# A change to a kernel

A Trainium2 kernel in raw Bass. Each change is traced through the code before it is run; then its result is given, and at the end why.

## The inputs

From the reference program:

~~~python
D_MODEL = 2048
BATCH = 1
SEQ = 256
DEPTH = 2
DEC_BATCH = 8
DEC_SEQ = 1
PAST_LEN = 2048
PAGE_SIZE = 128
N_EVEN = (DEPTH + 1) // 2
N_ODD = DEPTH // 2
HEAD_DIM = 128
H_A = D_MODEL // (2 * HEAD_DIM)
DK_A = HEAD_DIM
DV_A = HEAD_DIM
H_B = D_MODEL // (2 * HEAD_DIM)
DH_B = HEAD_DIM
MOBA_BLOCK = 256
MOBA_TOPK = 3
MOBA_QCHUNK = 16
ROT_DIM = DH_B // 4
ROPE_THETA = 500000.0
H_C = 8
DK_C = D_MODEL // H_C
DV_C = D_MODEL // H_C
RET_THETA = 10000.0
SCAN_CHUNK = 64
D_FF = 256 * ((8 * D_MODEL // 3 + 255) // 256)
CONV_W = 3
EPS = 1e-6
A_W = H_A * DK_A
B_W = H_B * DH_B
EVEN_IN = 4 * A_W + 3 * B_W
ODD_IN = 2 * H_C * DK_C + 2 * H_C * DV_C
PAGES_PER_BLOCK = MOBA_BLOCK // PAGE_SIZE
kernel_name = 'hgrn2_moba_retention_convffn_step'
_drawn_inputs = setup_inputs
def setup_inputs(seed: int = 0) -> dict:
    key = jax.random.key(seed)
    ks = jax.random.split(key, 24)
    f32 = jnp.float32
    n_pages = PAST_LEN // PAGE_SIZE
    used = DEC_BATCH * n_pages
    n_pool = used + max(1, used // 4)
    def nrm(k, shape, s):
        return jax.random.normal(k, shape, f32) * s
    perm = jax.random.permutation(ks[0], n_pool)
    page_table = perm[:used].reshape(DEC_BATCH, n_pages).astype(jnp.int32)
    return {
        'x_prompt': nrm(ks[1], (BATCH, SEQ, D_MODEL), 1.0),
        'x_sample': nrm(ks[2], (DEC_BATCH, DEC_SEQ, D_MODEL), 1.0),
        'cache_k': nrm(ks[3], (N_EVEN, n_pool, PAGE_SIZE, H_B, DH_B), 1.0),
        'cache_v': nrm(ks[4], (N_EVEN, n_pool, PAGE_SIZE, H_B, DH_B), 1.0),
        'page_table': page_table,
        'state_hgrn': nrm(ks[5], (N_EVEN, DEC_BATCH, H_A, DK_A, DV_A), 0.5),
        'state_ret': nrm(ks[6], (N_ODD, DEC_BATCH, H_C, DK_C, DV_C), 1.0),
        'state_conv': nrm(ks[7], (DEPTH, DEC_BATCH, CONV_W - 1, D_FF), 1.0),
        'norm_mix': 1.0 + nrm(ks[8], (DEPTH, D_MODEL), 0.05),
        'norm_ffn': 1.0 + nrm(ks[9], (DEPTH, D_MODEL), 0.05),
        'norm_final': 1.0 + nrm(ks[10], (D_MODEL,), 0.05),
        'w_in_even': nrm(ks[11], (N_EVEN, D_MODEL, EVEN_IN), D_MODEL ** -0.5),
        'w_out_even': nrm(ks[12], (N_EVEN, A_W + B_W, D_MODEL), (A_W + B_W) ** -0.5),
        'gn_hgrn': 1.0 + nrm(ks[13], (N_EVEN, A_W), 0.05),
        'lb_hgrn': nrm(ks[14], (N_EVEN, A_W), 0.5),
        'w_in_odd': nrm(ks[15], (N_ODD, D_MODEL, ODD_IN), D_MODEL ** -0.5),
        'w_out_odd': nrm(ks[16], (N_ODD, H_C * DV_C, D_MODEL), (H_C * DV_C) ** -0.5),
        'gn_ret': 1.0 + nrm(ks[17], (N_ODD, H_C * DV_C), 0.05),
        'w_ffn_in': nrm(ks[18], (DEPTH, D_MODEL, 2 * D_FF), D_MODEL ** -0.5),
        'conv_w': nrm(ks[19], (DEPTH, CONV_W, D_FF), CONV_W ** -0.5),
        'conv_b': nrm(ks[20], (DEPTH, D_FF), 0.01),
        'w_ffn_out': nrm(ks[21], (DEPTH, D_FF, D_MODEL), D_FF ** -0.5),
    }
def setup_inputs(seed=0):
    import zlib
    import numpy as np
    out = dict(_drawn_inputs(seed))
    spreads = {}
    factors = {'conv_b': 7.269}
    for name, (base, spread) in spreads.items():
        noise = np.random.default_rng([zlib.crc32(name.encode()), seed]).standard_normal(out[name].shape)
        drawn = base * np.exp(spread * noise) if base else spread * noise
        out[name] = jnp.asarray(drawn.astype(out[name].dtype))
    for name, factor in factors.items():
        out[name] = (out[name] * factor).astype(out[name].dtype)
    return out
~~~

## The kernel

This version passes the check below. Parts that the changes do not touch are left out, as marked.

~~~python
from contextlib import ExitStack
import numpy as np
import concourse.bass as bass
from concourse import mybir
F32 = mybir.dt.float32
F32R = mybir.dt.float32r
I32 = mybir.dt.int32
ALU = mybir.AluOpType
ACT = mybir.ActivationFunctionType
AX_X = mybir.AxisListType.X
P = 128
SEQ, DEC = 256, 8
TOK = SEQ + DEC
# ... lines 14 to 16 left out
HEADS = 8
# ... lines 18 to 39 left out
Z_QB, Z_KB, Z_VB, Z_QA, Z_FA, Z_IA, Z_GA = (HEADS * n for n in range(7))
ZE = 7 * HEADS
# ... lines 42 to 44 left out
class Steps:
    def __init__(self, sem, names):
        self.sem, self.names, self.K = sem, list(names), len(names)
        self.index = {n: k + 1 for k, n in enumerate(self.names)}
        assert len(self.index) == self.K
        self.next = 0
    def start(self, engine):
        engine.sem_inc(self.sem, 1)
    def one(self, name):
        assert self.names[self.next % self.K] == name, (self.names[self.next % self.K], name)
        self.next += 1
        return 1
    def at(self, name, turn=0):
        return turn * self.K + (1 + self.index[name])
    def before(self, turn):
        return turn * self.K + 1
class Phase:
    def __init__(self, kind, weights, first, tiles, ktu, src, t0):
        self.kind, self.w, self.first, self.n, self.ktu, self.src, self.t0 = kind, weights, first, tiles, ktu, src, t0
# ... lines 64 to 66 left out
def hybrid_step(nc, x_in, vecs, conv_state, w_even_in, w_even_out, w_odd_in, w_odd_out, w_f0_in, w_f0_o0, w_f0_o1,
# ... lines 68 to 71 left out
    with ctx:
        def sb(name, shape, dt=F32, stack=ctx):
            return stack.enter_context(nc.sbuf_tensor(name, shape, dt))
        def sem(name):
            return ctx.enter_context(nc.semaphore(name))
# ... lines 77 to 114 left out
        with ExitStack() as part:
            def se(name, shape, dt=F32):
                return sb(name, shape, dt, part)
            ze = se("ze", [P, ZE, TOK])
# ... lines 119 to 122 left out
            ropeb = se("ropeb", [32, 2, TOK])
            rt = se("rt", [32, 2, TOK])
            perm = se("perm", [32, 32])
# ... lines 126 to 216 left out
        def add(kind, w, first, tiles, ktu, src):
            phases.append(Phase(kind, w, first, tiles, ktu, src, phases[-1].end() if phases else 0))
            return phases[-1]
        E_IN = add("z_even", w_even_in, 0, ZE, 4, hA)
# ... lines 221 to 246 left out
        NV = Steps(sem("norm_vector"), ["lo", "sum"])
        NA = Steps(sem("norm_scalar"), ["square", "hi"])
        IV = Steps(sem("root_vector"), ["var", "n1", "n2", "rstd"])
        IA = Steps(sem("root_scalar"), ["ln", "rough"])
        FV = Steps(sem("ffn_vector"), ["a_prompt", "c1", "c2", "c3", "u_prompt", "u_sample", "hid_lo"])
        FA = Steps(sem("ffn_scalar"), ["history", "new_p", "new_s", "silu", "hid_hi"])
        y_ready, y_stored = sem("y_ready"), sem("y_stored")
        ab_cleared = sem("ab_cleared")
# ... lines 255 to 260 stand in the diff
        k_used, s_saved = sem("k_used"), sem("s_saved")
        kv_stored = sem("kv_stored")
        BV = Steps(sem("attn_vector"), ["masked", "max0", "max1", "negmax", "recip", "p0", "p1", "o_lo"])
        BA = Steps(sem("attn_scalar"), ["exp0", "exp1", "v_rows", "pT", "o_hi"])
        BP = Steps(sem("attn_tensor"), ["scores", "v_turned", "p_turned", "o"])
        GV = Steps(sem("hgrn_gates_vector"),
                   ["ls", "mxf", "cum", "c", "dk"] + [f"d{l}{s}" for l in range(LEVELS) for s in "lr"] + ["qe"])
        GA = Steps(sem("hgrn_gates_scalar"), ["abs", "exp", "ln", "ka", "fg", "dke", "levels"])
        gates_squashed = sem("gates_squashed")
        HV = Steps(sem("hgrn_vector"),
                   ["qdec", "vm", "qm"] + [f"{w}{c}" for c in range(2) for w in ("pra", "prb", "fold_a", "fold_b", "att")] + [ "s1", "s2", "s3", "s4"] + [f"sn{b}" for b in range(DEC)] + ["var", "n1", "n2", "rstd", "og", "gated", "o_lo"])
        HA = Steps(sem("hgrn_scalar"),
                   ["v_rows", "k_rows", "kv8", "ebl", "eb", "so8", "o_p", "o_s", "square", "lnv", "rough", "o_hi"])
        HP = Steps(sem("hgrn_tensor"),
# ... lines 275 to 278 left out
        SV = Steps(sem("sel_vector"), SVn)
        SA = Steps(sem("sel_scalar"), ["own", "G", "exp", "oexp"])
        SP_ = Steps(sem("sel_tensor"), ["own", "gates", "mxT", "mxb", "den"])
# ... lines 282 to 284 left out
        TV = Steps(sem("tail_vector"), ["pv", "sum", "lo"])
        TA = Steps(sem("tail_scalar"), ["hi"])
        QV = Steps(sem("ret_vector"),
# ... lines 288 to 290 left out
        QA = Steps(sem("ret_scalar"), ["silu", "v_rows", "kv0", "kv1", "kv2", "kv3", "o_p", "sfin", "ro0", "ro1", "ro2", "ro3", "o_s", "square", "lnv", "rough", "o_hi"])
        QP = Steps(sem("ret_tensor"), ["v_turned", "att", "k_turned", "t8", "o", "sfin", "kv0_0", "kv0_1", "kv0_2", "kv0_3",
# ... lines 293 to 295 left out
        XV, NFA = Steps(sem("final_sum"), ["sum"]), sem("final_square")
# ... lines 297 to 311 left out
        def _(sp):
# ... lines 313 to 315 left out
            def hgrn_states():
                sp.wait_ge(lo_done, 4 * ZE)
                for h in range(HEADS):
# ... lines 319 to 322 left out
                    sp.wait_ge(HV.sem, HV.at("s4", h))
# ... lines 324 to 337 left out
            def load_pair(p, i):
                for half in range(4):
                    n = p.ktu * P
                    row = i * 2 + (p.first + half // 2)
                    if not (isinstance(i, int) and p is phases[0] and i == 0):
                        row = row if isinstance(i, int) else sp.snap(row)
                        sp.wait_ge(lo_done, i * 8 + (p.u0 + 2 * half + 2 - SLOTS))
# ... lines 345 to 347 left out
                    sp.dma_start(raw[:, 2 * half:2 * half + 2, 0:n], src).then_inc(raw_landed[half], 16)
# ... lines 349 to 361 left out
        def _(pe):
            mm, tr = nc.tensor.matmul, nc.tensor.transpose
            for steps in (BP, HP, SP_, QP):
                steps.start(pe)
            def stream_tile(p, i, j, last_k=None):
                bank = st[j][:, 0:TOK]
                if not (isinstance(i, int) and p.t0 + 2 * i + j < 2):
                    pe.wait_ge(tile_free, 2 * i + (p.t0 + j - 1))
                for k in range(4):
                    pe.wait_ge(lo_done, 8 * i + (p.u0 + 4 * j + k + 1))
                    for q in range(p.ktu):
                        kt, c = k * p.ktu + q, slice(q * P, (q + 1) * P)
                        hi, lo = whi[:, 4 * j + k, c], wlo[:, 4 * j + k, c]
                        first, last = kt == 0, kt == 4 * p.ktu - 1
                        if p is E_IN and isinstance(i, int) and i == 0 and j == 0:
                            pe.wait_ge(first_lo, kt + 1)
                        if last_k is not None and last:
                            pe.wait_ge(NV.sem, NV.at("lo", MT * last_k - 1))
                        mm(bank, hi, p.src[0][:, kt, :], start=first, stop=False)
                        mm(bank, hi, p.src[1][:, kt, :], start=False, stop=False)
                        ins = mm(bank, lo, p.src[0][:, kt, :], start=False, stop=last)
                    ins.then_inc(unit_used, 1)
            def stream(p, a, b):
                with pe.Fori(a, b) as i:
                    for j in range(2):
                        stream_tile(p, i, j)
            def norm_sum(n):
                if n < 4:
                    pe.wait_ge(NV.sem, NV.before(MT * n))
                    pe.wait_ge(NA.sem, NA.before(MT * n))
                else:
                    pe.wait_ge(XV.sem, XV.before(MT))
                mm(m[5][:, 0:TOK], ones[:, :], acc[:, :], start=True, stop=True).then_inc(norm_summed, 1)
            def stream_under_norm(p, n):
                pe.wait_ge(NV.sem, NV.before(MT * n - 1))
                pe.wait_ge(NA.sem, NA.before(MT * n - 1))
                stream_tile(p, 0, 0, last_k=n)
# ... lines 399 to 411 stand in the diff
                q_, k_ = ze[:, Z_QB + h, :], ze[:, Z_KB + h, :]
                mm(st[1][:, 0:P], q_[:, 0:P], k_[:, 0:P], start=True, stop=False, skip_group_check=True)
                mm(st[1][:, P:384], q_[:, P:SEQ], k_[:, 0:SEQ], start=False, stop=True, skip_group_check=True)\
                    .then_inc(BP.sem, BP.one("scores"))
            def attention_values(h):
                pe.wait_ge(BV.sem, BV.at("masked", h))
                for c in range(2):
                    ins = tr(st[1][:, c * P:(c + 1) * P], ze[:, Z_VB + h, c * P:(c + 1) * P], ident[:, :])
                ins.then_inc(BP.sem, BP.one("v_turned"))
            def attention_weights(h):
                pe.wait_ge(BV.sem, BV.at("p1", h))
# ... lines 423 to 426 left out
            def attention_out(h):
                pe.wait_ge(BA.sem, BA.at("pT", h))
                mm(st[1][:, 0:SEQ], vtok[:, 0, :], pT[:, 0:SEQ], start=True, stop=False, skip_group_check=True)
                mm(st[1][:, P:SEQ], vtok[:, 1, :], pT[:, SEQ:384], start=False, stop=True, skip_group_check=True)\
                    .then_inc(BP.sem, BP.one("o"))
            def value_pages(b, first, last):
                if first == 0:
# ... lines 434 to 436 left out
                for g in range(first, last):
                    n = PAGES * b + g
                    pe.wait_ge(v_landed[n % VSLOTS], 16 * (n // VSLOTS + 1))
                    for j in range(4):
                        ins = mm(st[0][32 * j:32 * j + 8, 0:2 * P], Pb[:, g * HEADS:(g + 1) * HEADS], v_slot(n)[:, j * 2 * P:(j + 1) * 2 * P],
# ... lines 442 to 451 left out
            def hgrn_head(h):
# ... lines 453 to 464 left out
                tr(m[5][0:8, P:2 * P], ze[:, Z_IA + h, SEQ:TOK], ident[:, :]).then_inc(HP.sem, HP.one("t8"))
                pe.wait_ge(GV.sem, GV.before(h + 1))
# ... lines 467 to 476 left out
                pe.wait_ge(HV.sem, HV.at("att1", h))
# ... lines 478 to 507 left out
            def retention_stage(h, par, stage):
# ... lines 509 to 516 left out
                elif stage == 1:
                    pe.wait_ge(QV.sem, QV.at("kx2", h))
# ... lines 519 to 532 left out
                elif stage == 2:
                    pe.wait_ge(QV.sem, QV.at("att", h))
# ... lines 535 to 541 left out
                    pe.wait_ge(QV.sem, QV.at("k1", h))
# ... lines 543 to 547 left out
                    pe.wait_ge(QV.sem, QV.at("vm", h))
                    sample_updates(0, (1, 2, 5, 0))
                elif stage == 3:
                    pe.wait_ge(QV.sem, QV.at("s0_3", h))
# ... lines 552 to 554 left out
                elif stage == 4:
                    pe.wait_ge(QV.sem, QV.at("s1_3", h))
                    sample_out(1).then_inc(QP.sem, QP.one("so"))
                elif stage == 5:
                    pe.wait_ge(QA.sem, QA.at("ro3", h))
                    for e in range(2):
                        ins = mm(m[0][:, e * 8:(e + 1) * 8], ro4[:, e * P:(e + 1) * P], eye4[:, :], start=(e == 0), stop=(e == 1),
# ... lines 562 to 564 left out
                    for e in range(2):
                        ins = mm(m[1][:, 0:TOK], ones[:, :], roT[:, e, :], start=(e == 0), stop=(e == 1))
                    ins.then_inc(QP.sem, QP.one("ssum"))
                elif stage == 6:
                    pe.wait_ge(QA.sem, QA.at("square", h))
                    for e in range(2):
                        ins = mm(m[2][:, 0:TOK], ones[:, :], kr[:, e, :], start=(e == 0), stop=(e == 1))
                    ins.then_inc(QP.sem, QP.one("vsum"))
            def sample_updates(d, banks):
                for q in range(4):
                    r = slice(32 * q, 32 * q + 8)
                    mm(m[banks[q]][:, :], rkv[r, d * P:(d + 1) * P], rvm[r, :, :], start=True, stop=True, tile_position=(32 * q, 0))\
                        .then_inc(QP.sem, QP.one(f"kv{d}_{q}"))
            def sample_out(d):
                for b in range(DEC):
                    c = 32 * (b % 4)
                    ins = mm(m[3][c:c + 8, 0:RK], rqm[:, d, b, :], R0[:, d, b, :], start=(b < 4 and d == 0),
                             stop=(b >= 4 and d == 1), tile_position=(0, c))
                return ins
            pe.wait_ge(consts_set, 1)
            pe.wait_ge(const_landed, 16 * N_CONST)
            for j in range(2):
                stream_tile(E_IN, 0, j)
                if j == 0:
                    pe.wait_ge(first_squares, 4)
                    for t in range(MT):
# ... lines 591 to 622 stand in the diff
            mm(m[0][:, 0:64], ones[:, :], qk[:, :, :], start=True, stop=True).then_inc(SP_.sem, SP_.one("own"))
            Sv = S[:, :, :, :].rearrange("p b (j two) h -> p b j two h", two=2)
            for k in range(2):
                ins = mm(m[1][:, :], ones[:, :], Sv[:, :, :, k, :], start=(k == 0), stop=(k == 1))
            ins.then_inc(SP_.sem, SP_.one("gates"))
            pe.wait_ge(SV.sem, SV.at("tmax"))
            tr(m[2][0:64, 0:P], mxt[:, :, :].rearrange("p b h -> p (b h)"), ident[:, :]).then_inc(SP_.sem, SP_.one("mxT"))
            pe.wait_ge(SV.sem, SV.at("diag"))
            mm(m[3][:, 0:64], ones[0:64, :], dg[:, :], start=True, stop=True).then_inc(SP_.sem, SP_.one("mxb"))
            pe.wait_ge(SV.sem, SV.at("tsum"))
            mm(m[4][:, 0:64], ones[:, :], mxt[:, :, :], start=True, stop=True).then_inc(SP_.sem, SP_.one("den"))
# ... lines 634 to 636 left out
            pe.wait_ge(BV.sem, BV.before(HEADS))
            pe.wait_ge(BA.sem, BA.before(HEADS))
            pe.wait_ge(HV.sem, HV.before(HEADS))
            pe.wait_ge(HA.sem, HA.before(HEADS))
            pe.wait_ge(TV.sem, TV.before(1))
            pe.wait_ge(TA.sem, TA.before(1))
            stream(E_OUT, 0, MT // 2)
            for p in F0:
                if p.src is not hB:
                    pe.wait_ge(FV.sem, FV.before(p.need))
                if p is F0[0]:
                    stream_under_norm(p, 1)
                else:
                    stream(p, 0, p.n // 2)
            def project(h, s):
                stream_tile(O_IN, h * (ZH // 2) + s // 2, s % 2)
            pe.wait_ge(NV.sem, NV.before(MT * 2 - 1))
            pe.wait_ge(NA.sem, NA.before(MT * 2 - 1))
            stream_tile(O_IN, 0, 0, last_k=2)
# ... lines 656 to 670 left out
            pe.wait_ge(QV.sem, QV.before(HEADS))
            pe.wait_ge(QA.sem, QA.before(HEADS))
            stream(O_OUT, 0, MT // 2)
            for p in F1:
                if p.src is not hB:
                    pe.wait_ge(FV.sem, FV.before(p.need))
# ... lines 677 to 682 left out
        def _(act):
# ... lines 684 to 688 left out
            def hi_tile(p, i, j):
                for k in range(4):
                    if k % 2 == 0:
                        act.wait_ge(raw_landed[2 * j + k // 2], 16 * i + 16 * (p.u0 // 8 + 1))
                    if not (isinstance(i, int) and p.u0 + 8 * i == 0):
                        act.wait_ge(unit_used, 8 * i + (p.u0 + 4 * j + k + 1 - SLOTS))
                    n = p.ktu * P
                    A(whi[:, 4 * j + k, 0:n], raw[:, 4 * j + k, 0:n], ACT.Copy).then_inc(hi_done, 1)
# ... lines 697 to 705 left out
            def evac(p, i, j):
                t = 2 * i + j
                if p.kind.startswith("out_"):
                    n, g = p.norm
                    act.wait_ge(tile_free, t + (p.t0 + 1))
                    if p.kind == "out_final":
                        act.wait_ge(XV.sem, XV.before(t))
                        A(sq[:, :], tile(x, t), ACT.Square).then_inc(NFA, 1)
                    else:
                        norm_tile(n, t, g, hB if p.kind == "out_norm_hB" else hA)
                elif p.kind.startswith("ffn") and j == 0:
                    pair = i + p.pair0
                    act.wait_ge(FV.sem, FV.before(pair + FT * p.layer))
                    A(ab_s[:, :, 0:2], tile(cst, pair, 0, 2 * DEC).rearrange("p (b c) -> p b c", c=2), ACT.Copy)\
                        .then_inc(FA.sem, FA.one("history"))
                elif p.kind.startswith("ffn"):
                    pair = i + p.pair0
                    turn = pair + FT * p.layer
                    act.wait_ge(tile_free, 2 * i + (p.t0 + 1))
                    act.wait_ge(FA.sem, FA.at("history", turn))
                    A(tile(cout, pair, 0, PAD), ab[:, SEQ:SEQ + PAD], ACT.Copy).then_inc(FA.sem, FA.one("new_p"))
                    A(tile(cout, pair, PAD, PAD + 2 * DEC).rearrange("p (b c) -> p b c", c=2), ab_s[:, :, 1:3], ACT.Copy)\
                        .then_inc(FA.sem, FA.one("new_s"))
                    act.wait_ge(FV.sem, FV.at("c3", turn))
                    A(sil[:, :], cv1[:, :], ACT.Silu).then_inc(FA.sem, FA.one("silu"))
                    act.wait_ge(FV.sem, FV.at("u_sample", turn))
                    A(tile(hid1[0] if p.kind == "ffn_hid1" else hA[0], i), ug[:, :], ACT.Copy).then_inc(FA.sem, FA.one("hid_hi"))
# ... lines 733 to 737 left out
            def turn_over(p, nxt):
                for j in range(2):
                    if nxt is not None:
                        hi_tile(nxt, 0, j)
                    evac(p, p.n // 2 - 1, j)
# ... lines 743 to 817 left out
            def load_decay(h):
                act.dma_start(dmat[:, :], c_decay[bass.ds(h, 1), :, :].rearrange("o p n -> p (o n)")).then_inc(dm_landed, 16)
            def retention_stage(h, par, stage, more=True):
                z = ZH * par
                if stage == 0:
                    act.wait_ge(QV.sem, QV.before(h))
# ... lines 824 to 832 left out
                elif stage == 2:
                    if more:
                        act.wait_ge(QV.sem, QV.at("att", h))
# ... lines 836 to 851 left out
                elif stage == 5:
                    act.wait_ge(QP.sem, QP.at("so_turned", h))
                    A(roT[:, :, SEQ:TOK], m[0][:, 0:16].rearrange("p (e t) -> p e t", e=2), ACT.Copy).then_inc(QA.sem, QA.one("o_s"))
                    act.wait_ge(QV.sem, QV.at("oc", h))
                    A(kr[:, :, :], roT[:, :, :], ACT.Square).then_inc(QA.sem, QA.one("square"))
                elif stage == 6:
                    act.wait_ge(QV.sem, QV.at("var", h))
# ... lines 859 to 864 left out
                elif stage == 7:
                    act.wait_ge(r_sf_stored, 16 * h + 16)
                    act.wait_ge(QV.sem, QV.at("gated", h))
                    A(mixed[0][:, bass.ds(h * 2, 2), :], qr[:, :, :], ACT.Copy).then_inc(QA.sem, QA.one("o_hi"))
            act.wait_ge(vec_landed, 16)
            for c in range(4):
# ... lines 871 to 873 left out
                if c == 0:
                    hi_tile(E_IN, 0, 0)
            for c in range(4):
                A(ze[:, 4 * c:4 * c + 4, :], x[:, 4 * c:4 * c + 4, :], ACT.Square).then_inc(first_squares, 1)
            hi_tile(E_IN, 0, 1)
            rough_root(0)
            act.wait_ge(const_landed, 16 * N_CONST)
            def pick_query(b):
                act.wait_ge(q_spread, b)
                A(qm8[:, :], qt8[:, :], ACT.Copy, scale=eye8[:, bass.ds(b, 1)]).then_inc(q_picked, 1)
            def copy_query(b):
                act.wait_ge(q_spread, b + 1)
                act.wait_ge(k_used, PAGES * b)
# ... lines 887 to 893 stand in the diff
            for k in range(2):
                ins = A(qt8[:, k * 512:(k + 1) * 512], m[4 + k][0:8, :], ACT.Copy)
            ins.then_inc(q8_saved, 1)
            act.wait_ge(q8_saved, 1)
            pick_query(0)
            copy_query(0)
            with act.Fori(0, 7) as b:
# ... lines 901 to 911 stand in the diff
            nc.scalar.preload_act_table_set("natural_log_exp_and_others")
            act.wait_ge(unit_used, 4 * ZE)
            act.wait_ge(k_used, PAGES * DEC)
            act.wait_ge(gates_squashed, 2)
            act.wait_ge(SP_.sem, SP_.at("own"))
            A(own[:, :, :], m[0][:, 0:64].rearrange("p (h b) -> p b h", h=HEADS), ACT.Copy).then_inc(SA.sem, SA.one("own"))
            act.wait_ge(SP_.sem, SP_.at("gates"))
# ... lines 919 to 929 left out
            act.wait_ge(TV.sem, TV.at("sum"))
# ... lines 931 to 933 left out
            for j in range(2):
                hi_tile(E_OUT, 0, j)
            body(E_OUT)
            turn_over(E_OUT, F0[0])
            rough_root(1)
            for a, b in zip(F0, F0[1:] + [O_IN]):
# ... lines 940 to 942 left out
                turn_over(a, b)
# ... lines 944 to 947 left out
            def project(h, s):
                if isinstance(h, int) and h == HEADS - 1 and s >= ZH - 2:
                    hi_tile(O_OUT, 0, s % 2)
                else:
                    hi_tile(O_IN, h * (ZH // 2) + (s // 2 + 1), s % 2)
# ... lines 953 to 965 left out
            act.wait_ge(QV.sem, QV.before(HEADS))
# ... lines 967 to 969 left out
            turn_over(O_OUT, F1[0])
            rough_root(3)
            for a, b in zip(F1, F1[1:] + [None]):
                if a is F1[0]:
                    act.wait_ge(cst_landed, 32)
                body(a)
                turn_over(a, b)
            rough_root(4)
        @block.vector
        def _(dve):
            v = nc.vector
            for steps in (NV, FV, RV, BV, GV, HV, SV, TV, QV, IV, XV):
                steps.start(dve)
            def lo_tile(p, i, j):
                for k in range(4):
                    dve.wait_ge(hi_done, 8 * i + (p.u0 + 4 * j + k + 1))
                    n = p.ktu * P
                    v.tensor_tensor(wlo[:, 4 * j + k, 0:n], raw[:, 4 * j + k, 0:n], whi[:, 4 * j + k, 0:n].bitcast(F32),
                                    ALU.subtract).then_inc(lo_done, 1)
            def clear_sum(n):
                dve.wait_ge(norm_summed, n)
                v.memset(acc[:, :], 0.0).then_inc(acc_cleared, 1)
            def norm_tile(n, t, g, dst):
                dve.wait_ge(NA.sem, t * 2 + NA.at("hi", MT * (n - 1)))
                v.scalar_tensor_tensor(out=tile(dst[1], t), in0=tile(x, t), scalar=col(t + g),
                                       in1=tile(dst[0], t).bitcast(F32), op0=ALU.mult, op1=ALU.subtract)\
                    .then_inc(NV.sem, NV.one("lo"))
                dve.wait_ge(NA.sem, t * 2 + NA.at("square", MT * (n - 1)))
                dve.wait_ge(NV.sem, t * 2 + NV.at("lo", MT * (n - 1)))
                v.tensor_tensor(acc[:, :], acc[:, :], sq[:, :], ALU.add).then_inc(NV.sem, NV.one("sum"))
            def norm_factor(n):
                dve.wait_ge(norm_summed, n + 1)
                v.tensor_scalar(var[:, :], m[5][:, 0:TOK], 1.0 / D_MODEL, EPS, ALU.mult, ALU.add).then_inc(IV.sem, IV.one("var"))
            def refine(root, square, a, b, count, steps, turn):
                v.scalar_tensor_tensor(out=a, in0=square, scalar=-0.5, in1=root, op0=ALU.mult, op1=ALU.mult)\
                    .then_inc(count.sem, count.one(steps[0]))
                dve.wait_ge(count.sem, count.at(steps[0], turn))
                v.tensor_tensor(b, a, root, ALU.mult).then_inc(count.sem, count.one(steps[1]))
                dve.wait_ge(count.sem, count.at(steps[1], turn))
                v.scalar_tensor_tensor(out=root, in0=b, scalar=1.5, in1=root, op0=ALU.add, op1=ALU.mult)\
                    .then_inc(count.sem, count.one(steps[2]))
            def norm_root(n):
                dve.wait_ge(IA.sem, IA.at("rough", n))
                refine(rstd[:, :], var[:, :], sq[:, :], root_tmp[:, :], IV, ("n1", "n2", "rstd"), n)
                dve.wait_ge(IV.sem, IV.at("rstd", n))
            def evac(p, i, j):
# ... lines 1016 to 1019 left out
                if p.kind.startswith("z_"):
                    v.tensor_tensor(tile(ze if p.kind == "z_even" else zo, t), bank[:, 0:TOK], rstd[:, :], ALU.mult)\
                        .then_inc(tile_free, 1)
                elif p.kind.startswith("out"):
                    v.tensor_tensor(tile(x, t), bank[:, 0:TOK], tile(x, t), ALU.add).then_inc(tile_free, 1)
                    if p.kind == "out_final":
                        dve.wait_ge(NFA, t + 1)
                        dve.wait_ge(XV.sem, XV.before(t))
                        v.tensor_tensor(acc[:, :], acc[:, :], sq[:, :], ALU.add).then_inc(XV.sem, XV.one("sum"))
# ... lines 1029 to 1032 left out
                elif j == 0:
# ... lines 1034 to 1037 left out
                    v.tensor_tensor(ab[:, PAD:PAD + SEQ], bank[:, 0:SEQ], rstd[:, 0:SEQ], ALU.mult)\
                        .then_inc(FV.sem, FV.one("a_prompt"))
# ... lines 1040 to 1042 left out
                    v.tensor_scalar(cv1[:, :], ab[:, 0:CONV_OUT], col(pair + w), col(pair + (w + 3 * FT)), ALU.mult, ALU.add)\
                        .then_inc(FV.sem, FV.one("c1"))
                    dve.wait_ge(FV.sem, FV.at("c1", turn))
                    v.scalar_tensor_tensor(out=cv2[:, :], in0=ab[:, 1:1 + CONV_OUT], scalar=col(pair + (w + FT)), in1=cv1[:, :],
                                           op0=ALU.mult, op1=ALU.add).then_inc(FV.sem, FV.one("c2"))
                    dve.wait_ge(FV.sem, FV.at("c2", turn))
                    v.scalar_tensor_tensor(out=cv1[:, :], in0=ab[:, 2:2 + CONV_OUT], scalar=col(pair + (w + 2 * FT)), in1=cv2[:, :],
                                           op0=ALU.mult, op1=ALU.add).then_inc(FV.sem, FV.one("c3"))
                else:
# ... lines 1052 to 1057 left out
                    v.tensor_tensor(ug[:, 0:SEQ], sil[:, 0:SEQ], bt[:, 0:SEQ], ALU.mult).then_inc(FV.sem, FV.one("u_prompt"))
                    v.tensor_tensor(ug[:, SEQ:TOK], sil[:, PAD + SEQ:CONV_OUT:3], bt[:, SEQ:TOK], ALU.mult)\
                        .then_inc(FV.sem, FV.one("u_sample"))
                    dst = hid1 if p.kind == "ffn_hid1" else hA
                    dve.wait_ge(FA.sem, FA.at("hid_hi", turn))
                    v.tensor_tensor(tile(dst[1], i), ug[:, :], tile(dst[0], i).bitcast(F32), ALU.subtract)\
                        .then_inc(FV.sem, FV.one("hid_lo"))
# ... lines 1065 to 1070 left out
            def body(p):
                with dve.Fori(0, p.n // 2 - 1) as i:
                    for j in range(2):
                        lo_tile(p, i + 1, j)
                        evac(p, i, j)
            def turn_over(p, nxt):
                for j in range(2):
# ... lines 1078 to 1094 stand in the diff
                    kk = kring[:, g % 4, h * P:(h + 1) * P]
                    ins = v.tensor_tensor_reduce(kk, kk, qbc[:, h * P:(h + 1) * P], 1.0, 0.0, ALU.mult, ALU.add,
                                                 Sb[:, g, h:h + 1])
                ins.then_inc(k_used, 1)
            def save_scores(b):
                dve.wait_ge(k_used, PAGES * (b + 1))
                v.tensor_copy(S[:, bass.ds(b, 1), :, :].rearrange("p o g h -> p (o g h)"),
                              Sb[:, :, :].rearrange("p g h -> p (g h)")).then_inc(s_saved, 1)
                dve.wait_ge(s_saved, b + 1)
            def attention_softmax(h):
                dve.wait_ge(BP.sem, BP.at("scores", h))
                v.tensor_tensor(sm[:, :], st[1][:, 0:384], cau[:, :], ALU.add).then_inc(BV.sem, BV.one("masked"))
                dve.wait_ge(BV.sem, BV.at("masked", h))
                for k, (a, b) in enumerate(((0, P), (P, 384))):
                    v.tensor_reduce(mx2[:, k:k + 1], sm[:, a:b], AX_X, ALU.max).then_inc(BV.sem, BV.one(f"max{k}"))
                dve.wait_ge(BV.sem, BV.at("max1", h))
                v.tensor_scalar(nmx[:, :], mx2[:, :], -(P ** -0.5), None, ALU.mult).then_inc(BV.sem, BV.one("negmax"))
            def attention_scale(h):
                dve.wait_ge(BA.sem, BA.at("exp1", h))
                v.reciprocal(rl[:, :], lsum[:, :]).then_inc(BV.sem, BV.one("recip"))
                dve.wait_ge(BV.sem, BV.at("recip", h))
                for k, (a, b) in enumerate(((0, P), (P, 384))):
                    v.tensor_scalar(sm[:, a:b], sm[:, a:b], rl[:, k:k + 1], None, ALU.mult).then_inc(BV.sem, BV.one(f"p{k}"))
            def attention_out(h):
                dve.wait_ge(BA.sem, BA.at("o_hi", h))
                v.tensor_tensor(hA[1][:, HEADS + h, 0:SEQ], st[1][:, 0:SEQ], hA[0][:, HEADS + h, 0:SEQ].bitcast(F32),
                                ALU.subtract).then_inc(BV.sem, BV.one("o_lo"))
            def hgrn_gates(h, piece):
                par = h % 2
                f = ze[:, Z_FA + h, :]
                if piece == 0:
                    dve.wait_ge(GA.sem, GA.at("ln", h))
                    v.scalar_tensor_tensor(out=lsg[:, :], in0=f, scalar=0.0, in1=g1[:, :], op0=ALU.min, op1=ALU.subtract)\
                        .then_inc(GV.sem, GV.one("ls"))
                    v.scalar_tensor_tensor(out=g2[:, :], in0=f, scalar=0.0, in1=g1[:, :], op0=ALU.max, op1=ALU.add)\
                        .then_inc(GV.sem, GV.one("mxf"))
                elif piece == 1:
                    dve.wait_ge(GV.sem, GV.at("mxf", h))
                    v.tensor_tensor_scan(bcum[par][:, :], reset[:, :], lsg[:, 0:SEQ], 0.0, ALU.mult, ALU.add).then_inc(GV.sem, GV.one("cum"))
                    dve.wait_ge(GV.sem, GV.at("cum", h))
                    v.tensor_tensor(cdec[:, :], bcum[par][:, :], g2[:, 0:SEQ], ALU.add).then_inc(GV.sem, GV.one("c"))
                elif piece == 2:
                    dve.wait_ge(GV.sem, GV.at("c", h))
                    bl = bcum[par][:, :].rearrange("p (c n) -> p c n", n=CHUNK)[:, :, CHUNK - 1:CHUNK]
                    v.tensor_tensor(kd[par][:, :].rearrange("p (c n) -> p c n", n=CHUNK), bl.to_broadcast([P, NCH, CHUNK]),
                                    cdec[:, :].rearrange("p (c n) -> p c n", n=CHUNK), ALU.subtract).then_inc(GV.sem, GV.one("dk"))
                    for l in range(LEVELS):
# ... lines 1142 to 1146 left out
                        v.tensor_tensor(ev[:, :, 0:B], ref, cv[:, :, 0:B], ALU.subtract).then_inc(GV.sem, GV.one(f"d{l}l"))
                        v.tensor_tensor(ev[:, :, B:2 * B], bv[:, :, B:2 * B], ref, ALU.subtract).then_inc(GV.sem, GV.one(f"d{l}r"))
                else:
                    dve.wait_ge(GA.sem, GA.at("levels", h))
                    q_ = ze[:, Z_QA + h:Z_QA + h + 1, 0:SEQ].to_broadcast([P, LEVELS, SEQ])
                    v.tensor_tensor(QE[:, :, :], EL[:, :, :], q_, ALU.mult).then_inc(GV.sem, GV.one("qe"))
            def hgrn_head(h):
                par, more = h % 2, h + 1 < HEADS
                dve.wait_ge(HA.sem, HA.at("eb", h))
                v.tensor_tensor(qdec[:, :], ebt[:, :], ze[:, Z_QA + h, 0:SEQ], ALU.mult).then_inc(HV.sem, HV.one("qdec"))
                v.tensor_tensor(vm8[:, :, :], kv8[:, None, P:2 * P].to_broadcast([8, 8, P]), eye8[:, :, None].to_broadcast([8, 8, P]),
                                ALU.mult).then_inc(HV.sem, HV.one("vm"))
                v.tensor_tensor(qm[:, :, :], ze[:, Z_QA + h:Z_QA + h + 1, SEQ:TOK].to_broadcast([P, 8, 8]), eye[:, :, :], ALU.mult)\
                    .then_inc(HV.sem, HV.one("qm"))
                for c, (b0, b1) in enumerate(((m[0], m[1]), (m[3], m[4]))):
                    dve.wait_ge(HP.sem, HP.at(f"lev{c}", h))
                    if c:
                        dve.wait_ge(HV.sem, HV.at("att0", h))
                    v.tensor_tensor(pr[:, 0:4, :], b0[:, :].rearrange("p (l t) -> p l t", l=4), levm[:, 0:4, :], ALU.mult)\
                        .then_inc(HV.sem, HV.one(f"pra{c}"))
                    v.tensor_tensor(pr[:, 4:7, :], b1[:, 0:384].rearrange("p (l t) -> p l t", l=3), levm[:, 4:7, :], ALU.mult)\
                        .then_inc(HV.sem, HV.one(f"prb{c}"))
# ... lines 1169 to 1274 left out
            def retention_stage(h, par, stage):
                z = ZH * par
                if stage == 0:
                    for w, first, dst, s in (("q", z + Z_Q, qr, 1.0), ("k", z + Z_K, kr, RK ** -0.5)):
                        x1, x2 = zo[:, first, :], zo[:, first + 1, :]
                        if w == "q":
                            dve.wait_ge(QA.sem, QA.before(h))
                            dve.wait_ge(QP.sem, QP.before(h))
                            dve.wait_ge(QV.sem, QV.before(h))
                            dve.wait_ge(tile_free, ZH * h + (O_IN.t0 + ZH))
                        else:
                            dve.wait_ge(QV.sem, QV.at("qx2", h))
                        for a, b, o, op, n in ((x1, x2, 0, ALU.subtract, ("a", "b", "x1")), (x2, x1, 1, ALU.add, ("c", "d", "x2"))):
                            if o:
                                dve.wait_ge(QV.sem, QV.at(w + "x1", h))
                            v.scalar_tensor_tensor(out=r1[:, :], in0=a, scalar=s, in1=ropec[:, 0, :], op0=ALU.mult, op1=ALU.mult)\
                                .then_inc(QV.sem, QV.one(w + n[0]))
                            v.scalar_tensor_tensor(out=r2[:, :], in0=b, scalar=s, in1=ropec[:, 1, :], op0=ALU.mult, op1=ALU.mult)\
                                .then_inc(QV.sem, QV.one(w + n[1]))
                            dve.wait_ge(QV.sem, QV.at(w + n[1], h))
                            v.tensor_tensor(dst[:, o, :], r1[:, :], r2[:, :], op).then_inc(QV.sem, QV.one(w + n[2]))
                elif stage == 1:
                    dve.wait_ge(QP.sem, QP.at("att", h))
                    dve.wait_ge(dm_landed, 16 * h + 16)
                    v.tensor_tensor(aT[:, :], m[0][:, 0:384], dmat[:, :], ALU.mult).then_inc(QV.sem, QV.one("att"))
                    dve.wait_ge(QP.sem, QP.at("k_turned", h))
                    for s in range(2):
                        v.tensor_scalar(rk_[:, s, :], m[2][:, s * RK:(s + 1) * RK],
                                        sdec[:, bass.ds(h, 1), s:s + 1].rearrange("p o n -> p (o n)"), None, ALU.mult)\
                            .then_inc(QV.sem, QV.one(f"k{s}"))
                    for d in range(2):
                        ins = v.tensor_tensor(rqm[:, d, :, :], qr[:, d:d + 1, SEQ:TOK].to_broadcast([P, 8, 8]), reye[:, :, :], ALU.mult)
                    ins.then_inc(QV.sem, QV.one("qm"))
                    dve.wait_ge(QA.sem, QA.at("kv3", h))
                    v.tensor_tensor(rvm[:, :, :], rkv[:, None, RK:2 * RK].to_broadcast([P, 2, RK]),
                                    pairs[:, :, None].to_broadcast([P, 2, RK]), ALU.mult).then_inc(QV.sem, QV.one("vm"))
                elif stage in (2, 3):
                    dve.wait_ge(r_s0_landed, 32 * h + 32)
                    d = stage - 2
                    for q, bank in enumerate(((1, 2, 5, 0), (1, 2, 5, 4))[d]):
                        dve.wait_ge(QP.sem, QP.at(f"kv{d}_{q}", h))
                        v.scalar_tensor_tensor(out=R0[:, d, 2 * q:2 * q + 2, :], in0=R0[:, d, 2 * q:2 * q + 2, :],
                                               scalar=gam[:, bass.ds(h, 1)], in1=m[bank][:, :].rearrange("p (b e) -> p b e", b=2),
                                               op0=ALU.mult, op1=ALU.add).then_inc(QV.sem, QV.one(f"s{d}_{q}"))
                elif stage == 5:
                    dve.wait_ge(QP.sem, QP.at("ssum", h))
                    v.tensor_scalar(r1[:, :], m[1][:, 0:TOK], 1.0 / RK, None, ALU.mult).then_inc(QV.sem, QV.one("mean"))
                    dve.wait_ge(QV.sem, QV.at("mean", h))
                    v.tensor_tensor(roT[:, :, :], roT[:, :, :], r1[:, None, :].to_broadcast([P, 2, TOK]), ALU.subtract)\
                        .then_inc(QV.sem, QV.one("oc"))
                elif stage == 6:
                    dve.wait_ge(QP.sem, QP.at("vsum", h))
                    v.tensor_scalar(r2[:, :], m[2][:, 0:TOK], 1.0 / RK, EPS, ALU.mult, ALU.add).then_inc(QV.sem, QV.one("var"))
                    dve.wait_ge(QA.sem, QA.at("rough", h))
                    refine(qr[:, 0, :], r2[:, :], r1[:, :], qr[:, 1, :], QV, ("n1", "n2", "rstd"), h)
                elif stage == 7:
                    dve.wait_ge(QV.sem, QV.at("rstd", h))
# ... lines 1332 to 1334 left out
                    ins.then_inc(QV.sem, QV.one("og"))
                    dve.wait_ge(QV.sem, QV.at("og", h))
                    v.tensor_tensor(qr[:, :, :], roT[:, :, :], gate[:, :, :], ALU.mult).then_inc(QV.sem, QV.one("gated"))
                    dve.wait_ge(QA.sem, QA.at("o_hi", h))
                    v.tensor_tensor(mixed[1][:, bass.ds(h * 2, 2), :], qr[:, :, :], mixed[0][:, bass.ds(h * 2, 2), :].bitcast(F32),
                                    ALU.subtract).then_inc(QV.sem, QV.one("o_lo"))
            v.memset(ones[:, :], 1.0).then_inc(consts_set, 1)
            for t in range(MT):
# ... lines 1343 to 1345 left out
                if t == 3:
                    lo_tile(E_IN, 0, 0)
            lo_tile(E_IN, 0, 1)
            norm_factor(0)
            norm_root(0)
            with dve.Fori(0, 4) as i:
                for j in range(2):
                    lo_tile(E_IN, i + 1, j)
# ... lines 1354 to 1381 stand in the diff
            v.tensor_copy(vs[:, :, :], ze[:, Z_VB:Z_VB + HEADS, SEQ:TOK]).then_inc(SV.sem, SV.one("vs"))
            dve.wait_ge(SV.sem, SV.at("vs"))
            dve.wait_ge(unit_used, 4 * ZE)
            dve.wait_ge(hc_landed, 48)
            dve.wait_ge(gates_squashed, 2)
            select_blocks()
            dve.wait_ge(SV.sem, SV.before(1))
# ... lines 1389 to 1391 left out
            dve.wait_ge(HV.sem, HV.before(HEADS))
# ... lines 1393 to 1396 left out
            v.tensor_tensor(oS2[:, :, :], po[:, :, :].rearrange("p b h -> p h b"), vs[:, :, :], ALU.mult)\
                .then_inc(TV.sem, TV.one("pv"))
            dve.wait_ge(v_saved, DEC)
            dve.wait_ge(TV.sem, TV.at("pv"))
            v.tensor_tensor(oS2[:, :, :], oS2[:, :, :], oS[:, :, :], ALU.add).then_inc(TV.sem, TV.one("sum"))
            dve.wait_ge(TA.sem, TA.at("hi"))
            v.tensor_tensor(hA[1][:, HEADS:MT, SEQ:TOK], oS2[:, :, :], hA[0][:, HEADS:MT, SEQ:TOK].bitcast(F32), ALU.subtract)\
                .then_inc(TV.sem, TV.one("lo"))
            dve.wait_ge(kv_stored, 32)
            start_phase(E_OUT)
            for j in range(2):
                lo_tile(E_OUT, 0, j)
            body(E_OUT)
            turn_over(E_OUT, F0[0])
# ... lines 1411 to 1447 left out
            dve.wait_ge(QV.sem, QV.before(HEADS))
# ... lines 1449 to 1523 left out
def _constants():
# ... lines 1525 to 1532 left out
    perm = np.zeros((32, 32), f)
# ... lines 1534 to 1618 left out
~~~

## The check

Each version is built for the chip and then run in the instruction-level simulator with its race detector on. The run must end, and the outputs must be finite and agree with the reference within bounds. A version can fail by a data race, a semaphore race, a deadlock, NaN or inf, wrong values, a read of memory that it has not written, or a refusal by the build. The simulator fills memory that was never written with NaN and refuses most reads of bytes that still belong to an earlier tile.

## Change 1, to the kernel above

~~~diff
--- before.py
+++ after.py
@@ -255,6 +255,8 @@
         cst_landed, cout_stored = sem("cst_landed"), sem("cout_stored")
         RP = sem("rope_swapped")
         RV = Steps(sem("rope_vector"), ["cos", "sin", "add"])
+        sample_swapped = sem("sample_swapped")
+        UV = Steps(sem("sample_rope_vector"), ["cos", "sin", "add"])
         q8_turned, q8_saved, q_picked, q_spread, q_copied = sem("q8_turned"), sem("q8_saved"), sem("q_picked"), sem("q_spread"), sem("q_copied")
         pt_landed = sem("pt_landed")
         k_landed = [sem(f"k_landed{n}") for n in range(4)]
@@ -399,13 +401,15 @@
                 norm_sum(n)
                 stream_tile(p, 0, 1)
                 stream(p, 1, p.n // 2)
-            def rope(first, turn0):
+            def swap_samples():
+                mm(m[0][0:32, 0:HEADS * DEC], perm[:, :], ze[0:32, Z_QB:Z_QB + HEADS, SEQ:TOK], start=True, stop=True).then_inc(sample_swapped, 1)
+            def rope(first, turn0, cols):
                 for half in range(2):
                     for t in range(4):
                         n = turn0 + 4 * half + t
-                        if half:
+                        if n >= 4:
                             pe.wait_ge(RV.sem, RV.at("sin", n - 4))
-                        mm(m[t][0:32, 0:TOK], perm[:, :], ze[0:32, first + 4 * half + t, :], start=True, stop=True).then_inc(RP, 1)
+                        mm(m[t][0:32, 0:cols], perm[:, :], ze[0:32, first + 4 * half + t, 0:cols], start=True, stop=True).then_inc(RP, 1)
             def attention_scores(h):
                 pe.wait_ge(BV.sem, BV.before(h))
                 pe.wait_ge(BA.sem, BA.before(h))
@@ -591,32 +595,35 @@
                         ins = mm(m[5][:, 0:TOK], ones[:, :], ze[:, t, :], start=(t == 0), stop=(t == MT - 1))
                     ins.then_inc(norm_summed, 1)
             stream(E_IN, 1, 4)
+            stream_tile(E_IN, 4, 0)
             pe.wait_ge(tile_free, HEADS)
-            rope(Z_QB, 0)
-            pe.wait_ge(RV.sem, RV.before(HEADS))
+            swap_samples()
+            stream_tile(E_IN, 4, 1)
+            pe.wait_ge(UV.sem, UV.at("add"))
             for h in range(HEADS):
                 ins = tr(m[4 + h // 4][0:8, (h % 4) * P:(h % 4 + 1) * P], ze[:, Z_QB + h, SEQ:TOK], ident[:, :])
             ins.then_inc(q8_turned, 1)
+            stream_tile(E_IN, 5, 0)
             def spread_query():
                 for k in range(2):
                     ins = mm(m[4 + k][:, :], ones[0:8, :], qm8[:, k * 512:(k + 1) * 512], start=True, stop=True)
                 ins.then_inc(q_spread, 1)
             pe.wait_ge(q_picked, 1)
             spread_query()
-            for j in range(2):
-                stream_tile(E_IN, 4, j)
+            stream_tile(E_IN, 5, 1)
             with pe.Fori(0, 7) as b:
                 for c in range(3):
                     for j in range(2):
-                        stream_tile(E_IN, b * 3 + (5 + c), j)
+                        stream_tile(E_IN, b * 3 + (6 + c), j)
                     if c == 1:
                         pe.wait_ge(q_picked, b + 2)
                         pe.wait_ge(q_copied, b + 1)
                         spread_query()
-            stream(E_IN, 26, 28)
+            stream(E_IN, 27, 28)
+            rope(Z_QB, 0, SEQ)
             pe.wait_ge(tile_free, ZE)
             pe.wait_ge(q_copied, DEC)
-            rope(Z_KB, HEADS)
+            rope(Z_KB, HEADS, TOK)
             pe.wait_ge(RV.sem, RV.before(2 * HEADS))
             pe.wait_ge(s_saved, DEC)
             pe.wait_ge(SV.sem, SV.at("qk"))
@@ -887,7 +894,7 @@
                 for k in range(2):
                     ins = A(qbc[:, k * 512:(k + 1) * 512], m[4 + k][:, :], ACT.Copy)
                 ins.then_inc(q_copied, 1)
-            for i in range(1, 5):
+            for i in range(1, 6):
                 for j in range(2):
                     hi_tile(E_IN, i, j)
             act.wait_ge(q8_turned, 1)
@@ -901,11 +908,10 @@
                 pick_query(b + 1)
                 for c in range(3):
                     for j in range(2):
-                        hi_tile(E_IN, b * 3 + (5 + c), j)
+                        hi_tile(E_IN, b * 3 + (6 + c), j)
                 copy_query(b + 1)
-            for i in (26, 27):
-                for j in range(2):
-                    hi_tile(E_IN, i, j)
+            for j in range(2):
+                hi_tile(E_IN, 27, j)
             act.wait_ge(tile_free, ZE)
             A(ze[:, Z_IA:Z_IA + HEADS, :], ze[:, Z_IA:Z_IA + HEADS, :], ACT.Silu).then_inc(gates_squashed, 1)
             A(ze[:, Z_GA:Z_GA + HEADS, :], ze[:, Z_GA:Z_GA + HEADS, :], ACT.Sigmoid).then_inc(gates_squashed, 1)
@@ -1078,17 +1084,27 @@
                     if nxt is not None:
                         lo_tile(nxt, 0, j)
                     evac(p, p.n // 2 - 1, j)
-            def rope(first, turn0):
+            def sample_rope():
+                z_ = ze[0:32, Z_QB:Z_QB + HEADS, SEQ:TOK]
+                r0, r1_ = (rt[:, k, 0:HEADS * DEC].rearrange("p (h b) -> p h b", h=HEADS) for k in range(2))
+                c_, s_ = (ropeb[:, k:k + 1, SEQ:TOK].to_broadcast([32, HEADS, DEC]) for k in range(2))
+                dve.wait_ge(sample_swapped, 1)
+                v.tensor_tensor(r0, z_, c_, ALU.mult).then_inc(UV.sem, UV.one("cos"))
+                v.tensor_tensor(r1_, m[0][0:32, 0:HEADS * DEC].rearrange("p (h b) -> p h b", h=HEADS), s_, ALU.mult).then_inc(UV.sem, UV.one("sin"))
+                dve.wait_ge(UV.sem, UV.at("sin"))
+                v.tensor_tensor(z_, r0, r1_, ALU.add).then_inc(UV.sem, UV.one("add"))
+                dve.wait_ge(UV.sem, UV.at("add"))
+            def rope(first, turn0, cols):
                 with dve.Fori(0, 2) as half:
                     for t in range(4):
                         n = half * 4 + (turn0 + t)
-                        z_ = ze[0:32, bass.ds(half * 4 + (first + t), 1), :].rearrange("p o n -> p (o n)")
+                        z_ = ze[0:32, bass.ds(half * 4 + (first + t), 1), 0:cols].rearrange("p o n -> p (o n)")
                         dve.wait_ge(RP, n + 1)
                         dve.wait_ge(RV.sem, RV.before(n))
-                        v.tensor_tensor(rt[:, 0, :], z_, ropeb[:, 0, :], ALU.mult).then_inc(RV.sem, RV.one("cos"))
-                        v.tensor_tensor(rt[:, 1, :], m[t][0:32, 0:TOK], ropeb[:, 1, :], ALU.mult).then_inc(RV.sem, RV.one("sin"))
+                        v.tensor_tensor(rt[:, 0, 0:cols], z_, ropeb[:, 0, 0:cols], ALU.mult).then_inc(RV.sem, RV.one("cos"))
+                        v.tensor_tensor(rt[:, 1, 0:cols], m[t][0:32, 0:cols], ropeb[:, 1, 0:cols], ALU.mult).then_inc(RV.sem, RV.one("sin"))
                         dve.wait_ge(RV.sem, RV.at("sin", n))
-                        v.tensor_tensor(z_, rt[:, 0, :], rt[:, 1, :], ALU.add).then_inc(RV.sem, RV.one("add"))
+                        v.tensor_tensor(z_, rt[:, 0, 0:cols], rt[:, 1, 0:cols], ALU.add).then_inc(RV.sem, RV.one("add"))
             def score_page(b, g):
                 dve.wait_ge(k_landed[g % 4], 64 * b + 16 * (g // 4 + 1))
                 for h in range(HEADS):
@@ -1354,28 +1370,36 @@
                     evac(E_IN, i, j)
             dve.wait_ge(const_landed, 16 * N_CONST)
             dve.wait_ge(tile_free, HEADS)
-            rope(Z_QB, 0)
+            lo_tile(E_IN, 5, 0)
+            sample_rope()
+            evac(E_IN, 4, 0)
+            lo_tile(E_IN, 5, 1)
+            evac(E_IN, 4, 1)
             share = (3, 3, 3, 3, 2, 2)
             with dve.Fori(0, 7) as b:
                 g = 0
                 dve.wait_ge(q_copied, b + 1)
                 for n, k in enumerate(share):
-                    lo_tile(E_IN, b * 3 + (5 + n // 2), n % 2)
-                    evac(E_IN, b * 3 + (4 + n // 2), n % 2)
+                    lo_tile(E_IN, b * 3 + (6 + n // 2), n % 2)
+                    evac(E_IN, b * 3 + (5 + n // 2), n % 2)
                     for _ in range(k):
                         score_page(b, g)
                         g += 1
                 save_scores(b)
             dve.wait_ge(q_copied, DEC)
-            for n in range(4):
-                lo_tile(E_IN, 26 + n // 2, n % 2)
-                evac(E_IN, 25 + n // 2, n % 2)
-                for g in range(4 * n, 4 * n + 4):
+            for n in range(2):
+                lo_tile(E_IN, 27, n)
+                evac(E_IN, 26, n)
+                for g in range(5 * n, 5 * n + 5):
                     score_page(DEC - 1, g)
-            turn_over(E_IN, None)
+            for n in range(2):
+                for g in range(10 + 3 * n, 13 + 3 * n):
+                    score_page(DEC - 1, g)
+                evac(E_IN, 27, n)
             save_scores(DEC - 1)
+            rope(Z_QB, 0, SEQ)
             dve.wait_ge(tile_free, ZE)
-            rope(Z_KB, HEADS)
+            rope(Z_KB, HEADS, TOK)
             dve.wait_ge(RV.sem, RV.before(2 * HEADS))
             v.tensor_tensor(qk[:, :, :], ze[:, Z_QB:Z_QB + HEADS, SEQ:TOK], ze[:, Z_KB:Z_KB + HEADS, SEQ:TOK], ALU.mult)\
                 .then_inc(SV.sem, SV.one("qk"))
~~~

### Trace

1. Hunks in order.
 - Semaphores: new `sample_swapped`, and `UV = Steps(sem("sample_rope_vector"), ["cos", "sin", "add"])`.
 - PE helpers: `swap_samples` writes `m[0][0:32, 0:64]` from `perm` and the sample columns of `ze`. `rope` gains `cols`, and its wait condition becomes `n >= 4`.
 - PE main: tile (4,0) moves before the swap and (4,1) after it; a wait on `UV.at("add")` replaces `RV.before(HEADS)`; (5,0) and (5,1) go around the first `spread_query`; the loop uses pairs b*3+6+c; pair 27 comes last; the Q rope over SEQ columns moves to the end.
 - ACT: hi tiles for pairs 1..5, then 6..26 in the loop, then 27.
 - DVE helpers: new `sample_rope` on `rt`, `ropeb`, `m[0]` and `ze`; `rope` gains `cols`.
 - DVE main: `lo_tile` 5 around `sample_rope`, evacuation of pair 4, loop shifted by one pair, pages of the last sample redistributed, Q rope after `save_scores`.

2. Operands of the swap. `perm` is [32,32], and the moving operand is `ze[0:32, 0:8, 256:264]`, 32 partitions by 64 elements. The output is 64 fp32, 256 bytes of one bank. The element order is h*8+b, and DVE reads it back as "p (h b) -> p h b". PE waits on `const_landed` before its first tile and on `tile_free` 8 before the swap, so both operands are written. The shapes are sound.

3. Operands of `sample_rope`. `rt[:, k, 0:64]` lies inside TOK = 264 columns. `ropeb[:, k:k+1, SEQ:TOK]` is [32,1,8] and broadcasts to [32,8,8]. All start at partition 0, so no two SBUF inputs start in different quadrants. The second product has one PSUM input and one SBUF input. DVE waits on `const_landed` and `tile_free` 8 first. These are legal and initialised.

4. Can both engines reach the swap? DVE's first loop ends with lo tiles through pair 4 and evacuations through pair 3, so `tile_free` = 8.
 - PE (4,0) needs `tile_free` 2*4+0-1 = 7 and `lo_done` 33..36, both present. It brings `unit_used` to 36.
 - ACT `hi_tile(5,0)`, taking SLOTS as the eight slots that `4 * j + k` indexes, needs `unit_used` 33..36; the definition line is left out. It gives `hi_done` 41..44.
 - DVE `lo_tile(5,0)` needs `hi_done` 41..44 and proceeds.
 - PE passes `tile_free` 8 and issues the swap; `sample_swapped` becomes 1.
 DVE therefore passes `dve.wait_ge(sample_swapped, 1)`.

5. What values does `UV.sem` take? `index` gives cos 1, sin 2, add 3. `at` returns `turn * self.K + (1 + self.index[name])`, so `at("sin")` = 3 and `at("add")` = 4. The extra 1 presumes a call of `start`, which does `engine.sem_inc(self.sem, 1)`. `one` returns only 1 per step.
 Who starts `UV`? The DVE list is `for steps in (NV, FV, RV, BV, GV, HV, SV, TV, QV, IV, XV):`. It has RV and IV but no UV, and the diff does not alter it. The PE list is `(BP, HP, SP_, QP)`. The opening lines of ACT are left out, but they are also unchanged, while the name `UV` enters only with this diff; no added line calls `UV.start`.

6. Run it. The semaphore starts at 0. The cos product makes it 1 and the sin product makes it 2. The next DVE instruction is `dve.wait_ge(UV.sem, UV.at("sin"))`, a wait for 3. The only further increment is `UV.one("add")`, which sits behind this wait in the same DVE queue. The skill page on the Vector engine's state calls that queue one in-order queue. Nothing can raise 2 to 3, whatever the timing.

7. Who else stops? PE streams (4,1), for which `tile_free` 8 suffices, then waits at `pe.wait_ge(UV.sem, UV.at("add"))` for 4. Even with all three increments the count would be 3, so this wait is unsatisfiable too. ACT finishes `hi_tile(5,1)` and waits on `q8_turned` 1, which PE never gives. The waits are forward waits on a count never produced, so no engine escapes. The assertion in `one` passes, because the names come in order cos, sin, add, so the builder's bookkeeping does not object.

8. Remaining places, briefly: the shifted loop. At b = 0 PE streams pairs 6,7,8 while DVE lowers 6,7,8 and evacuates 5,6,7. At b = 3 it is 15,16,17 against evacuations 14,15,16. At b = 6 it is 24,25,26 against 23,24,25. PE (7,1) needs `tile_free` 14, given by evac(6,1), and its spread comes before pair 8. ACT `hi_tile(8,1)` needs `unit_used` 61..64, given by (7,1), before `copy_query(1)`. The order is consistent.

9. The tail: pair 27 needs `tile_free` 53 and 54 from evac(26,0) and evac(26,1). Pages are 0..4, 5..9, 10..12, 13..15, sixteen in all, and pair 27 is evacuated as tiles 54 and 55. The key-page loads are left out, so their pacing stays unexamined.

10. Reuse of banks by the late ropes. Q turns 0..3 write `m[0]`..`m[3]` without an RV wait; the one earlier reader, the sample sin product, would be covered by the wait for UV add. K turn 8 waits on `RV.at("sin", 4)` = 15, which covers the reader of turn 4 in `m[0]`; turn 11 waits on the sin of turn 7. So dropping `RV.before(HEADS)` loses no bank protection. RV itself is started, and `RV.before(16)` = 49 matches 1 + 48.

11. Slice form: `z_` with 0:256 keeps a size-1 middle dimension before "p o n -> p (o n)". The kernel already does this on a sliced `sdec[:, bass.ds(h, 1), s:s + 1]`, so this form has a precedent of the same kind.

12. Weighing. The schedule, operands and bank reuse hold up on the printed lines. The missing start of `UV` does not: DVE is expected to stand at a wait for 3 with the count at 2, on every schedule, early in the even phase and before any wrong value can reach an output. The forecast is a hang.

Verdict before the run: it deadlocks (chance of passing: 2 in 100).

### Result

The version deadlocked.

~~~text
DeadlockException: Deadlock detected!
simulate(): machine quiescent with 24 timeline(s) still parked — deadlock:
  core 0 I-10876: parked on SemWait { wait: SyncWait { sync_type: semaphore, id: 134, ant_name: Some("sample_rope_vector"), wait_mode: sem_ge_imm, wait_value: Some(3), wait_reg: None }, receive_overhead_ns: 7 }
  core 0 I-1254: parked on SemWait { wait: SyncWait { sync_type: semaphore, id: 134, ant_name: Some("sample_rope_vector"), wait_mode: sem_ge_imm, wait_value: Some(4), wait_reg: None }, receive_overhead_ns: 29 }
  core 0 I-18079: parked on SemWait { wait: SyncWait { sync_type: semaphore, id: 114, ant_name: Some("lo_done"), wait_mode: sem_ge_reg, wait_value: None, wait_reg: Some("SP_tmp_86") }, receive_overhead_ns: 0 }
[cut]
~~~

## Trying a fix

Steps 5 to 7 found it: "sample_rope_vector" is `UV`. I-10876's wait_value 3 matches DVE's `UV.at("sin")`, I-1254's 4 matches PE's `UV.at("add")`; both presume `start`. `UV` must join DVE's list, which alone increments it. The message is cut; `lo_done` likely starves behind them.

~~~diff
--- before.py
+++ after.py
@@ -985,5 +985,5 @@
         def _(dve):
             v = nc.vector
-            for steps in (NV, FV, RV, BV, GV, HV, SV, TV, QV, IV, XV):
+            for steps in (NV, FV, RV, UV, BV, GV, HV, SV, TV, QV, IV, XV):
                 steps.start(dve)
             def lo_tile(p, i, j):
~~~

With the opening increment, cos and sin bring `UV.sem` to 3 and add brings it to 4, so both parked waits are met. The added increment comes first in the same DVE queue and adds no buffer or bank. What stays open is what the early stop hid: the shifted pairs, the late Q rope and the left-out page loads. The printed waits for these agree, so a pass is likely. Chance of passing: 88 in 100.

The patched version passed the check.

The run confirms that one start of `UV` ends the hang and that the shifted schedule passes in the simulator; the patched version was not run on a chip. The patch cures the fault, adds no wait and gives up nothing. The try's "`UV` must join DVE's list" is too strict: the base needs one early `start`, which PE's `(BP, HP, SP_, QP)` could also issue. The printed start lists of PE and DVE name every other `Steps` counter that those engines advance in the printed lines; the start lines of ACT are left out.

## Why change 1 failed

The deciding rule is one start per `Steps` object: `at` includes a base of 1 that only `start` posts. It comes from the code. Before the change the Q rope counted on `RV`, which is in the vector start list, so its waits had their base.

A chip would hang too: the count never reaches the value awaited, and the hang page of the Trainium skill lists unsatisfiable semaphore waits as a cause. That is not run.

The trace in hindsight. The forecast was right. Steps 5 and 6 decided it, and step 7 correctly adds the tensor wait.

Step 4 took SLOTS as eight with its definition left out, and said so. Steps 2 and 3 take `const_landed` to cover `perm` and `ropeb`, whose loads are left out. Step 5 could not see the opening of the scalar block, but noted that the diff leaves it unchanged; the unmet wait for 3 confirms that no start was there.

The patched version's pass supports steps 8 to 11 in the simulator: the shifted loop, the page split, the bank reuse and the slice form. The trace named no second fault, and the run showed none.

To carry over. When a change adds a counter object whose wait values include a base posted by a separate start call, check that some engine makes that call once, in a start list or elsewhere, and compare each wait value with the increments actually issued before it.
